# A change to a kernel

A Trainium2 kernel in Tile. Each change is traced through the code before it is run; then its result is given, and at the end why.

## The inputs

From the reference program:

~~~python
D_MODEL = 2048
BATCH = 1
SEQ = 256
DEPTH = 1
HEAD_DIM = 128
ATTN_HEADS = 8
ATTN_KV_HEADS = 2
ATTN_GROUP = ATTN_HEADS // ATTN_KV_HEADS
WINDOW = 128
ATTN_BLOCK = 128
N_BUCKETS = 32
MAX_DISTANCE = 128
DN_HEADS = 8
DN_KEY_DIM = 128
DN_VAL_DIM = 128
CONV_WIDTH = 5
DN_CHUNK = 64
MIX_WIDTH = ATTN_HEADS * HEAD_DIM + DN_HEADS * DN_VAL_DIM
PEER_HEADS = 8
PEER_NKEYS = 128
PEER_EXPERTS = PEER_NKEYS * PEER_NKEYS
PEER_QDIM = 256
PEER_HALF = PEER_QDIM // 2
PEER_TOPK = 16
PEER_BLOCK = 128
DEEPNORM_ALPHA = (2.0 * DEPTH) ** 0.25
DEEPNORM_BETA = (8.0 * DEPTH) ** -0.25
LN_EPS = 1e-5
RMS_EPS = 1e-6
SPLIT_SIZES = (ATTN_HEADS * HEAD_DIM, ATTN_KV_HEADS * HEAD_DIM, ATTN_KV_HEADS * HEAD_DIM,
               DN_HEADS * DN_KEY_DIM, DN_HEADS * DN_KEY_DIM, DN_HEADS * DN_VAL_DIM, DN_HEADS * DN_VAL_DIM,
               2 * DN_HEADS, 2 * DN_HEADS)
IN_WIDTH = int(sum(SPLIT_SIZES))
SPLIT_POINTS = tuple(int(c) for c in np.cumsum(SPLIT_SIZES)[:-1])
def setup_inputs(seed: int = 0) -> dict:
    key = jax.random.key(seed)
    ks = jax.random.split(key, 17)
    f32 = jnp.float32
    nrm = lambda k, shape, scale: jax.random.normal(k, shape, f32) * scale
    x = nrm(ks[0], (BATCH, SEQ, D_MODEL), 1.0)
    w_in = nrm(ks[1], (DEPTH, D_MODEL, IN_WIDTH), D_MODEL ** -0.5)
    conv_w = nrm(ks[2], (DEPTH, CONV_WIDTH, CONV_CH), CONV_WIDTH ** -0.5)
    a_log = jnp.log(jax.random.uniform(ks[3], (DEPTH, 2, DN_HEADS), f32, 1.0, 16.0))
    dt = jnp.exp(jax.random.uniform(ks[4], (DEPTH, 2, DN_HEADS), f32, math.log(1e-3), math.log(1e-1)))
    dt_bias = dt + jnp.log(-jnp.expm1(-dt))
    dn_norm_w = 1.0 + nrm(ks[5], (DEPTH, DN_VAL_DIM), 0.02)
    attn_sink = nrm(ks[6], (DEPTH, ATTN_HEADS), 0.5)
    rel_bias = nrm(ks[7], (N_BUCKETS, ATTN_HEADS), 0.5)
    w_out = nrm(ks[8], (DEPTH, MIX_WIDTH, D_MODEL), MIX_WIDTH ** -0.5 * DEEPNORM_BETA)
    ln1_g = 1.0 + nrm(ks[9], (DEPTH, D_MODEL), 0.02)
    ln1_b = nrm(ks[10], (DEPTH, D_MODEL), 0.02)
    peer_wq = nrm(ks[11], (DEPTH, D_MODEL, PEER_HEADS * PEER_QDIM), D_MODEL ** -0.5)
    peer_keys = nrm(ks[12], (DEPTH, 2, PEER_NKEYS, PEER_HALF), PEER_HALF ** -0.5)
    peer_u = nrm(ks[13], (DEPTH, PEER_EXPERTS, D_MODEL), D_MODEL ** -0.5)
    peer_v = nrm(ks[14], (DEPTH, PEER_EXPERTS, D_MODEL), DEEPNORM_BETA * PEER_HEADS ** -0.5)
    ln2_g = 1.0 + nrm(ks[15], (DEPTH, D_MODEL), 0.02)
    ln2_b = nrm(ks[16], (DEPTH, D_MODEL), 0.02)
    return {"x": x, "w_in": w_in, "conv_w": conv_w, "a_log": a_log, "dt_bias": dt_bias,
            "dn_norm_w": dn_norm_w, "attn_sink": attn_sink, "rel_bias": rel_bias, "w_out": w_out,
            "ln1_g": ln1_g, "ln1_b": ln1_b, "peer_wq": peer_wq, "peer_keys": peer_keys,
            "peer_u": peer_u, "peer_v": peer_v, "ln2_g": ln2_g, "ln2_b": ln2_b}
def setup_inputs(seed=0):
    import zlib
    import numpy as np
    out = dict(_drawn_inputs(seed))
    spreads = {}
    factors = {'dn_norm_w': 7.108, 'attn_sink': 41.436, 'ln2_g': 7.541, 'ln2_b': 7.966, 'rel_bias': 4.424}
    for name, (base, spread) in spreads.items():
        noise = np.random.default_rng([zlib.crc32(name.encode()), seed]).standard_normal(out[name].shape)
        drawn = base * np.exp(spread * noise) if base else spread * noise
        out[name] = __import__('jax').numpy.asarray(drawn.astype(out[name].dtype))
    for name, factor in factors.items():
        out[name] = (out[name] * factor).astype(out[name].dtype)
    return out
~~~

## The kernel

This version passes the check below. Parts that the changes do not touch are left out, as marked.

~~~python
# ... lines 1 to 3 stand in the diff
from concourse import mybir
F32 = mybir.dt.float32
F32R = mybir.dt.float32r
BF16 = mybir.dt.bfloat16
F16 = mybir.dt.float16
U32 = mybir.dt.uint32
I32 = mybir.dt.int32
AF = mybir.ActivationFunctionType
ALU = mybir.AluOpType
AX = mybir.AxisListType
PSUM = bass.MemoryType.PSUM
DRAM = bass.MemoryType.DRAM
P = 128
T = 256
TB = 2
D = 2048
# ... lines 20 to 23 left out
ALPHA = 2.0 ** 0.25
# ... lines 25 to 28 left out
GATE = 2.0 ** 14
NJ = 128
JH = 64
AHEAD = 200
ORDER = [0, 1, 4, 5, 2, 6, 7, 3]
LAST = {3: 0, 6: 4, 7: 7}
GROUP = 8
XP = [(0, 1), (1, 3), (4, 4), (8, 4), (12, 4)]
WAV = [(0, 1), (1, 3), (4, 3), (7, 3), (10, 3), (13, 3)]
WARM = 12
WARM1 = 10
UP = 2
DECAYS = {(1, 1): (2, 3), (2, 1): (3, 4), (3, 1): (4, 5), (3, 4): (5, 6), (4, 1): (6, 8)}
EXPS = {(2, 4): (2, 4), (4, 4): (4, 8)}
DEEP = 8
LATE = 4
# ... lines 45 to 50 stand in the diff
    nc = tc.nc
    show = dbg or (lambda *_: None)
    ctx = ExitStack()
    with ctx:
        base = ctx.enter_context(tc.tile_pool(name="base", bufs=1))
        stm = ctx.enter_context(tc.tile_pool(name="stm", bufs=2))
        sml = ctx.enter_context(tc.tile_pool(name="sml", bufs=2))
        psum = ctx.enter_context(tc.tile_pool(name="psum", bufs=4, space=PSUM))
        dram = ctx.enter_context(tc.tile_pool(name="dram", bufs=1, space=DRAM))
        def gps():
            t = psum.tile([P, 512], F32, tag="g", name="gps", bufs=2)
            return t
        turn = [False, 0]
        def fps():
            turn[1] += turn[0]
            return (gps, sps)[turn[1] % 2]()
        def cps():
            t = psum.tile([P, 512], F32, tag="c", name="cps", bufs=4)
            return t
        def sps():
            t = psum.tile([P, 512], F32, tag="s", name="sps", bufs=2)
            return t
        def row(src):
            return bass.AP(tensor=src.tensor, offset=src.offset, ap=[[0, P], [1, D]])
        share = [128]
        depth = [stm, 4]
        def stream(src, w=512, into=None):
            n = src.shape[1]
            raw = stm.tile([P, 1024], F32, tag="raw", name="raw", bufs=3)
            nc.sync.dma_start(raw[:, :n], src)
            parts = []
            for c in range(0, n, w):
                if into:
                    hi, lo = (t[:, c // w] for t in into)
                else:
                    hi = depth[0].tile([P, 512], F32R, tag="hi", name="hi", bufs=depth[1])
                    lo = depth[0].tile([P, 512], F32R, tag="lo", name="lo", bufs=depth[1])
                m = w - share[0]
                with tc.high_priority(offset=AHEAD):
                    nc.scalar.activation(hi[:, :w], raw[:, c:c + w], AF.Copy)
                    nc.vector.tensor_sub(lo[:, :m], raw[:, c:c + m], hi[:, :m].bitcast(F32))
                    if m < w:
                        nc.gpsimd.tensor_sub(lo[:, m:w], raw[:, c + m:c + w], hi[:, m:w].bitcast(F32))
                parts.append((hi, lo))
            return parts
        def stationary(src):
            for half in range(2):
                parts = stream(src[half])
                for k in range(8):
                    hi, lo = parts[k // 4]
                    c = slice(k % 4 * P, k % 4 * P + P)
                    yield half * 8 + k, hi[:, c], lo[:, c]
        def block(src, m2):
            ps = fps()
            for kt, hi, lo in stationary(src):
                big = lambda s, e: nc.tensor.matmul(ps, hi, m2[:, kt].rearrange("p a t -> p (a t)"), start=s, stop=e)
                small = lambda: nc.tensor.matmul(ps[:, :T], lo, m2[:, kt, 0], start=False, stop=False)
# ... lines 108 to 114 left out
        def pieces(src, m2):
            ps = fps()
            for kt, hi, lo in stationary(src):
                for i, (w, s) in enumerate(((hi, 0), (hi, 1), (lo, 0))):
# ... lines 119 to 123 left out
        def narrow(src, m2):
            gen = pieces(src, m2)
            while True:
                try:
                    next(gen)
                except StopIteration as e:
                    return e.value
        def w_out_mms(acc, parts, p, first, last, tbs=(0, 1)):
            for c, (hi, lo) in enumerate(parts):
                for tb in tbs:
                    r = slice(tb * P, tb * P + P)
                    for j, (n, w) in enumerate(((0, hi), (0, lo), (1, hi))):
                        nc.tensor.matmul(acc[tb], mix2[:, p * 2 + c, n, r], w, start=first and c + j == 0,
                                         stop=last and c == 1 and j == 2)
        def w_out_quarter(q, acc):
            for p in ORDER:
                w_out_mms(acc, stream(a["w_out"][q, p]), p, p == ORDER[0], p == ORDER[-1])
                yield
        def gather(ps, out):
            tmp = uw.tile([P, T], F32, tag="tmp", name="tmp")
            nc.scalar.activation(tmp, ps[:, T:], AF.Copy)
            nc.vector.tensor_add(out, ps[:, :T], tmp)
        ident = base.tile([P, P], F32)
        nc.gpsimd.dma_start(ident, a["c_ident"])
        mhalf = base.tile([P, 4], F32)
        nc.vector.memset(mhalf, -0.5)
        def scales(st):
# ... lines 151 to 154 left out
            rs = sml.tile([P, 1], F32, tag="rs", name="rs")
            nc.gpsimd.tensor_tensor(rs, ve, mhalf[:, :1], op=ALU.pow)
            nb = sml.tile([P, 1], F32, tag="nb", name="nb")
            nc.vector.scalar_tensor_tensor(nb, mv[:, 0:1], -1.0, rs, op0=ALU.mult, op1=ALU.mult)
            return rs, nb, mv[:, 0:1]
        mpool = ctx.enter_context(tc.tile_pool(name="mpool", bufs=1))
        x2 = mpool.tile([P, KT, 2, T], F32R, tag="m2", name="x2")
        hnat_d = dram.tile([T, D], F32)
# ... lines 163 to 166 left out
        V = nc.vector
        G = nc.gpsimd
        with tc.tile_pool(name="mixp", bufs=1) as mixp:
            mix2 = mixp.tile([P, KT, 2, T], F32R)
            with tc.tile_pool(name="fc", bufs=1) as fc, tc.tile_pool(name="fw", bufs=2) as fw:
# ... lines 172 to 174 left out
                def load_x(k, n):
                    raw = big("xr").rearrange("p (k u) t -> p k (u t)", u=2)[:, :n]
                    nc.sync.dma_start(raw, a["xT"][:, k * T:(k + n) * T].rearrange("p (k t) -> p k t", t=T))
                    return k, n, raw
                def split_x(k, n, raw):
                    nc.scalar.activation(x2[:, k:k + n, 0], raw, AF.Copy)
                    nc.vector.tensor_sub(x2[:, k:k + n, 1], raw, x2[:, k:k + n, 0].bitcast(F32))
                rest = fw.tile([P, 512], BF16, tag="c2", name="rest", bufs=5)
                V.memset(rest, 0.0)
                pw = cps()
                for _ in range(WARM):
# ... lines 186 to 188 left out
                pav = [gps() for _ in range(TB)]
                share[0] = 0
                xs = [load_x(*XP[0])]
                for m, (k0, n) in enumerate(WAV):
                    if m < len(XP):
                        split_x(*xs[m])
                    parts = stream(a["w_av"][:, k0 * 288:(k0 + n) * 288], 288)
                    if m + 1 < len(XP):
                        xs.append(load_x(*XP[m + 1]))
                    for k, (hi, lo) in enumerate(parts):
                        kt = k0 + k
                        c = slice(0, 288)
                        for tb in range(TB):
                            r = slice(tb * P, tb * P + P)
                            nc.tensor.matmul(pav[tb][:, :288], x2[:, kt, 0, r], hi[:, c], start=kt == 0, stop=False)
                            nc.tensor.matmul(pav[tb][:, :288], x2[:, kt, 0, r], lo[:, c], start=False, stop=False)
                            nc.tensor.matmul(pav[tb][:, :288], x2[:, kt, 1, r], hi[:, c], start=False,
                                             stop=kt == KT - 1)
                for tb in range(TB):
                    V.tensor_copy(ba[:, tb], pav[tb][:, 256:288])
                    nc.scalar.activation(avs[:, tb].rearrange("p g d -> p (g d)"), pav[tb][:, :256], AF.Copy)
                share[0] = 128
# ... lines 211 to 234 left out
                nc.scalar.activation(beta, ba[:, :, 0:16], AF.Exp, scale=-1.0)
# ... lines 236 to 240 left out
                V.scalar_tensor_tensor(y, z, -1.0, z, op0=ALU.mult, op1=ALU.max)
                nc.scalar.activation(y, y, AF.Exp, scale=-1.0)
# ... lines 243 to 250 left out
                for k in (15, 13, 11, 9, 7, 5, 3):
                    V.scalar_tensor_tensor(p, p, 1.0 / k, s2, op0=ALU.add, op1=ALU.mult)
                V.scalar_tensor_tensor(p, p, 1.0, s, op0=ALU.add, op1=ALU.mult)
                V.tensor_scalar_max(z, z, 0.0)
                V.scalar_tensor_tensor(z, p, 2.0, z, op0=ALU.mult, op1=ALU.add)
                nc.scalar.activation(nea, nea, AF.Exp)
                g = gt("g")
                V.scalar_tensor_tensor(g, z, -1.0, b16(nea), op0=ALU.mult, op1=ALU.mult)
# ... lines 259 to 266 left out
                for i in range(2):
# ... lines 268 to 270 left out
                    pads.append(t)
                def decay(h):
                    pd = cps()
# ... lines 274 to 277 left out
                    for tb in range(TB):
                        for d in range(2):
                            m = tb * 2 + d
                            col = gc[:, tb, d * 8 + h:d * 8 + h + 1]
                            V.scalar_tensor_tensor(at[:, h, m], pd[:, m * P:m * P + P], col, negm[:, d],
                                                   op0=ALU.subtract, op1=ALU.add)
# ... lines 284 to 286 left out
                def decay_exp(h0, h1):
                    nc.scalar.activation(at[:, h0:h1], at[:, h0:h1], AF.Exp)
                    for h in range(h0, h1):
                        nc.scalar.activation(lm[:, h, 1::2], lm[:, h, 1::2], AF.Exp, scale=-1.0)
                split = lambda x: x.rearrange("p (b t) -> p b t", b=TB)
                m4 = lambda t: t.rearrange("p (b d) i -> p b d i", b=TB)
                def conv(i, h, out):
                    pad = pads[(h * 3 + i) % 2]
                    nc.scalar.activation(pad[:, 2:T + 2], narrow(a["wT"][10 + i * 8 + h], x2), AF.Copy)
                    ch = i * 8 + h
                    cv = fw.tile([P, T], F32, tag="t1", name="cv", bufs=8)
                    nc.scalar.activation(cv, pad[:, 0:T], AF.Copy, scale=cw[:, ch, 0:1])
                    for o in range(1, 5):
                        V.scalar_tensor_tensor(cv, pad[:, o:o + T], cw[:, ch, o:o + 1], cv,
                                               op0=ALU.mult, op1=ALU.add)
# ... lines 302 to 379 left out
                def chain(h):
# ... lines 381 to 384 left out
                    def flip(x):
                        pt = cps()
# ... lines 387 to 389 left out
                    def off(x, li):
                        pp = cps()
# ... lines 392 to 403 left out
                    nb = fw.tile([P, 1], F32, tag="nb", name="nb")
# ... lines 405 to 426 left out
                    for tb in range(TB):
                        nc.scalar.activation(kd[:, tb], ptk[:, tb * P:tb * P + P], AF.Copy,
                                             scale=ek[:, tb, tb * 8 + h:tb * 8 + h + 1])
# ... lines 430 to 453 left out
                    for tb in range(TB):
                        d = 1 - tb
                        nc.scalar.activation(ob[:, tb], pkq[:, tb, 1], AF.Copy,
                                             scale=eg[:, tb, d * 8 + h:d * 8 + h + 1])
                    yield
                    pv2 = cps()
                    for tb, y2 in enumerate((rb[:, 0], rv[:, 1])):
                        nc.tensor.matmul(pv2[:, tb * P:tb * P + P], xf[tb + 1], y2, start=True, stop=True)
                    V.tensor_copy(vn[:, 1], pv2[:, 0:P])
                    nc.scalar.activation(vn[:, 2], pv2[:, P:2 * P], AF.Copy, scale=brk[:, 1, 0:1])
                    yield
                    s3 = fw.tile([P, TB], F32, tag="s3", name="s3")
                    for tb in range(TB):
                        po = cps()
# ... lines 468 to 473 left out
                    G.tensor_tensor(s3, s3, ris[:, h, 1], op=ALU.mult)
                    V.tensor_scalar(s3, s3, 1.0 / (128 * 128), RMS_EPS, op0=ALU.mult, op1=ALU.add)
                    G.tensor_tensor(s3, s3, mhalf[:, :TB], op=ALU.pow)
                    V.scalar_tensor_tensor(s3, s3, QK_SCALE, rqs[:, h], op0=ALU.mult, op1=ALU.mult)
                    for tb in range(TB):
                        nc.scalar.activation(rv[:, tb], ob[:, tb], AF.Copy, scale=s3[:, tb:tb + 1])
# ... lines 480 to 483 left out
                def gate_block(h):
                    zt = fw.tile([P, T], F32, tag="zt", name="zt")
                    nc.scalar.activation(zt, narrow(a["wT"][34 + h], x2), AF.Silu)
                    nc.scalar.activation(mix2[:, 8 + h, 0], zt, AF.Copy)
                    G.tensor_sub(mix2[:, 8 + h, 1], zt, mix2[:, 8 + h, 0].bitcast(F32))
                def finish(h):
                    zt = fw.tile([P, T], F32, tag="zt", name="zt")
                    G.tensor_add(zt, mix2[:, 8 + h, 0].bitcast(F32), mix2[:, 8 + h, 1].bitcast(F32))
                    pot = cps()
                    for tb in range(TB):
                        nc.tensor.transpose(pot[:, tb * P:tb * P + P], rvs[:, h, tb], ident)
                    V.scalar_tensor_tensor(zt, pot[:, :T], nw, zt, op0=ALU.mult, op1=ALU.mult)
                    nc.scalar.activation(mix2[:, 8 + h, 0], zt, AF.Copy)
                    V.tensor_sub(mix2[:, 8 + h, 1], zt, mix2[:, 8 + h, 0].bitcast(F32))
                ka = fc.tile([P, KVH, T], F32)
                def key_block(kv):
                    nc.scalar.activation(ka[:, kv], narrow(a["wT"][8 + kv], x2), AF.Copy)
                def bias_table():
                    oneh = big("oneh").rearrange("p m i -> p (m i)")[:33, :511]
                    nc.gpsimd.dma_start(oneh, a["c_bucket"])
                    pf = cps()
# ... lines 505 to 508 left out
                    nc.gpsimd.dma_start(fw_d[:, :, :511], bass.AP(tensor=fd.tensor, offset=fd.offset,
                                                                  ap=[[511, AH], [0, P], [1, 511]]))
                def query_block(h):
                    qa = fw.tile([P, T], F32, tag="qa", name="qa")
                    ps = yield from pieces(a["wT"][h], x2)
                    nc.scalar.activation(qa, ps, AF.Copy)
                    yield
                    return qa
                def attend(h, qa):
                    bias = fw.tile([P, 384], F32, tag="bias", name="bias")
                    nc.gpsimd.dma_start(bias, bass.AP(tensor=fw_d.tensor, offset=fw_d.offset + h * P * 512 + 127,
                                                      ap=[[511, P], [1, 384]]))
                    kv = h // 4
                    pss = sps()
# ... lines 523 to 526 left out
                    for qb in range(TB):
                        c0 = (1 - qb) * P
                        V.scalar_tensor_tensor(sc[:, qb], psv[:, qb], QK_SCALE, bias[:, c0:c0 + T],
                                               op0=ALU.mult, op1=ALU.add)
                    mx = fw.tile([P, TB], F32, tag="mx", name="mx")
                    V.reduce_max(mx, sc, axis=AX.X)
                    V.tensor_scalar(mx, mx, sink[:, h:h + 1], -1.0, op0=ALU.max, op1=ALU.mult)
# ... lines 534 to 541 left out
                    for qb in range(TB):
                        nc.scalar.activation(sc[:, qb], sc[:, qb], AF.Copy, scale=den[:, qb:qb + 1])
                    yield
                    ppt = sps()
# ... lines 546 to 549 left out
                    pt = fw.tile([P, 2, T], F32, tag="pt", name="pt", bufs=1)
                    nc.scalar.activation(pt.rearrange("p k t -> p (k t)"), ppt, AF.Copy)
                    yield
                    po = sps()
                    for kb in range(2):
                        nc.tensor.matmul(po[:, :T], avs[:, kb, kv], pt[:, kb], start=kb == 0, stop=kb == 1)
                    nc.scalar.activation(mix2[:, h, 0], po[:, :T], AF.Copy)
                    V.tensor_sub(mix2[:, h, 1], po[:, :T], mix2[:, h, 0].bitcast(F32))
                    yield
                def pump(gen, n):
                    for _ in range(n):
                        next(gen, None)
                turn[0] = True
                preps = [prepare(h) for h in range(DH)]
                next(preps[0])
                pg = cps()
# ... lines 566 to 584 left out
                pgt = cps()
# ... lines 586 to 599 left out
                for h in range(DH + 1):
                    for n, i in enumerate((h, h, h - 1, h - 1, h)):
                        if 0 <= i < DH and (h or n):
                            next(preps[i], None)
# ... lines 604 to 609 left out
                share[0] = 256
                for h, n in enumerate((10, 6, 4, 3, 3, 2, 4)):
# ... lines 612 to 614 left out
                share[0] = 128
                def pairs():
                    for h in range(0, DH, 2):
                        for _ in zip(chain(h), chain(h + 1)):
# ... lines 619 to 624 left out
                def attention():
                    qa = yield from query_block(0)
                    for h in range(AH):
                        gen = attend(h, qa)
                        next(gen)
                        yield
                        if h + 1 < AH:
                            qa = yield from query_block(h + 1)
                        for _ in gen:
                            yield
                for k, _ in enumerate(attention()):
# ... lines 636 to 638 left out
                    if k == 6 * AH - 4:
                        accs = [[gps(), gps()]]
                        first = w_out_quarter(0, accs[0])
                    if 6 * AH - 4 <= k < 6 * AH - 1:
                        pump(first, 2)
                for _ in chains:
                    pass
                pump(first, 8)
            show("mix2", mix2.bitcast(F32))
            with tc.tile_pool(name="lnp", bufs=1) as lnp:
                hx = lnp.tile([P, TB, D], F32)
# ... lines 650 to 653 left out
                accs += [[cps(), cps()], [cps(), cps()], [sps(), sps()]]
                st = [lnp.tile([P, 4, 6], F32, name=f"st{tb}") for tb in range(TB)]
                h2 = mpool.tile([P, KT, 2, T], F32R, tag="m2", name="h2")
                def drain(tb, q):
                    c = slice(q * 512, q * 512 + 512)
                    V.scalar_tensor_tensor(hx[:, tb, c], hx[:, tb, c], ALPHA, accs[q][tb], op0=ALU.mult, op1=ALU.add)
# ... lines 660 to 665 left out
                def norm1(tb):
                    if tb:
                        pw = sps()
# ... lines 669 to 671 left out
                    rs, nb, _ = scales(st[tb])
                    for q in range(4):
                        y = hx[:, tb, q * 512:q * 512 + 512]
                        nc.scalar.activation(y, y, AF.Identity, scale=rs, bias=nb)
                        pth = cps()
# ... lines 677 to 680 left out
                        for k in range(4):
                            kt = q * 4 + k
                            V.tensor_scalar(ht[:, k], pv4[:, k], gb1[:, 0, kt:kt + 1], gb1[:, 1, kt:kt + 1],
                                            op0=ALU.mult, op1=ALU.add)
                        o = lambda s: h2[:, q * 4:q * 4 + 4, s, tb * P:tb * P + P]
                        nc.scalar.activation(o(0), ht, AF.Copy)
                        V.tensor_sub(o(1), ht, o(0).bitcast(F32))
                    nc.gpsimd.dma_start(hnat_d[tb * P:tb * P + P], hx[:, tb])
                for _ in w_out_quarter(1, accs[1]):
                    pass
                drains(0)
                held = {}
                for n, _ in enumerate(w_out_quarter(2, accs[2])):
                    if n >= 8 - HOLD:
                        held[ORDER[len(held)]] = hold(ORDER[len(held)])
                drains(1)
                for tb in range(TB):
                    for n, p in enumerate(ORDER):
                        if p not in held:
                            held[p] = hold(p)
                        w_out_mms(accs[3], held[p], p, n == 0, n == 7, (tb,))
                    if tb == 0:
                        drains(2)
                    drain(tb, 3)
                    norm1(tb)
# ... lines 706 to 712 stand in the diff
        nc.gpsimd.dma_start(back, a["c_back"])
        one = up.tile([P, 2], F32)
        V.memset(one, 1.0)
        places = [up.tile([P, TB, JH], U32, name=f"places{h}") for h in range(2)]
        totals = up.tile([P, 4], F32)
        rows_d = [[dram.tile([NL, P + 1], F32, name=f"rows{h}{tb}") for tb in range(TB)] for h in range(2)]
        iota = up.tile([P, P], F16)
        nc.gpsimd.dma_start(iota, a["c_iota"])
        it = up.tile([P, T], F16)
        jt = up.tile([P, T], F16)
        gp = up.tile([P, 2, T], F16)
        twin = up.tile([P, P, 2], F16)
        V.tensor_copy(twin, iota[:, :, None].to_broadcast([P, P, 2]))
        iota16 = iota[:, None, :16].to_broadcast([P, 16, 16])
        rctx = ExitStack()
        deep = rctx.enter_context(tc.tile_pool(name="deep", bufs=1))
        uw = rctx.enter_context(tc.tile_pool(name="uwr", bufs=2))
        rt = rctx.enter_context(tc.tile_pool(name="rt", bufs=2))
# ... lines 731 to 738 left out
        def score(h, part, qt):
            if part == 0:
                scs[h] = [cps(), None]
# ... lines 742 to 745 left out
            if part == 1:
                sc = rt.tile([P, TB, 2, P], F32, tag="sc", name="sc", bufs=8)
                nc.scalar.activation(sc.rearrange("p a b c -> p (a b c)"), pss, AF.Copy)
                scs[h][1] = sc
        def top16(src, val, idx, w):
            V.max(val[:, 0:8], src)
            V.max_index(idx[:, 0:8], val[:, 0:8], src)
            V.match_replace(w, val[:, 0:8], src, -3.0e38)
            V.max(val[:, 8:16], w)
            V.max_index(idx[:, 8:16], val[:, 8:16], w)
        def route(h):
            sc = scs[h][1]
            for tb in range(TB):
                sv = rt.tile([P, 2, 16], F32, tag="sv", name="sv")
                si = rt.tile([P, 2, 16], U32, tag="si", name="si")
# ... lines 761 to 767 left out
                ti = rt.tile([P, 3, 16], U32, tag="ti", name="ti")
# ... lines 769 to 777 left out
                for part in range(2):
                    V.tensor_tensor(oh[:, part], ab[:, part, :, None].to_broadcast([P, 16, 16]), iota16,
                                    op=ALU.is_equal)
                    V.tensor_tensor(oh[:, part], oh[:, part], sf[:, part, None, :].to_broadcast([P, 16, 16]),
                                    op=ALU.mult)
                    V.tensor_reduce(rout[tb][part][:, h], oh[:, part], axis=AX.X, op=ALU.add)
                yield
        def gates(tb):
# ... lines 786 to 792 left out
            V.tensor_reduce(sm, gv, axis=AX.X, op=ALU.add)
            V.reciprocal(sm, sm)
            V.tensor_tensor(gv, gv, b8(sm[:, :, None]), op=ALU.mult)
            show(f"ri{tb}", rout[tb][0])
            show(f"rj{tb}", rout[tb][1])
            show(f"rg{tb}", gv)
            pr = cps()
            for n in range(3):
                nc.tensor.transpose(pr[:, n * P:n * P + P], rout[tb][n].rearrange("p h s -> p (h s)"), ident)
            r = slice(tb * P, tb * P + P)
# ... lines 803 to 805 left out
            V.tensor_scalar_mul(gp[:, 0, r], pg, GATE)
            V.scalar_tensor_tensor(gp[:, 1, r], pg, GATE, gp[:, 0, r], op0=ALU.mult, op1=ALU.subtract)
        def spread(stage):
            j0 = JH if stage else 0
            for t0 in range(0, T, 8):
                pgm = cps()
                pair = lambda x, n: x.rearrange("p (g u) -> p g u", u=2)[:, :, None, :].to_broadcast([P, 4, n, 2])
                ts = slice(t0, t0 + 8)
                oa = uw.tile([P, 4, P, 2], F16, tag="oa", name="oa", bufs=1)
                V.tensor_tensor(oa, twin[:, None].to_broadcast([P, 4, P, 2]), pair(it[:, ts], P), op=ALU.is_equal)
                ob = uw.tile([P, 4, JH, 2], F16, tag="obb", name="obb")
                V.tensor_tensor(ob, twin[:, None, j0:j0 + JH].to_broadcast([P, 4, JH, 2]), pair(jt[:, ts], JH),
                                op=ALU.is_equal)
                gb = uw.tile([P, 2, 4, JH, 2], F16, tag="gb", name="gb")
                for n in range(2):
                    V.tensor_tensor(gb[:, n], ob, pair(gp[:, n, ts], JH), op=ALU.mult)
                for t in range(8):
# ... lines 823 to 832 stand in the diff
        def u_block(j):
            ps = block(a["u"][j], h2)
# ... lines 835 to 880 stand in the diff
                for part in range(2):
                    q = q_block(h, part)
                    if last:
                        score(*last)
                    last = q
                    yield
            for j in range(NJ):
                u_block(j)
                if j == 0:
                    score(*last)
                done[0] = j + 1
                yield
        done = [0]
        turn[:] = True, 0
        share[0] = 256
        work = blocks()
        next(work), next(work), next(work)
        depth[:] = deep, DEEP
        for h in range(8):
            for n, _ in enumerate(route(h)):
                if n != 3:
                    next(work)
        for tb in range(TB):
            gates(tb)
            next(work)
        rctx.close()
# ... lines 907 to 980 stand in the diff
                    nc.sync.dma_start(tail[:, n], hnat_d[n * P:n * P + P]) if k == 0 else None
                    yield
                for n in range(2, 4):
                    nc.sync.dma_start(tail[:, n], row(a["ln2" if k else "ln1"][n - 2]))
                    yield
                if k == 0:
                    for n, op in ((2, ALU.mult), (3, ALU.add)):
                        for c in range(0, D, 1024):
                            nc.gpsimd.tensor_tensor(tail[:, 0:2, c:c + 1024], tail[:, 0:2, c:c + 1024],
# ... lines 990 to 1005 stand in the diff
                nc.scalar.activation(y, y, AF.Identity, scale=rs, bias=nb[0])
                nc.gpsimd.tensor_tensor(y, y, g, op=ALU.mult)
                nc.gpsimd.tensor_tensor(y, y, b, op=ALU.add)
# ... lines 1009 to 1044 stand in the diff
    f = np.float32
    tri = np.stack([r <= c, r >= c], 1).astype(f)
    neg = np.where(tri > 0, f(0), f(NEG)).astype(f)
    lvl = np.stack([((r // (2 * b) == c // (2 * b)) & (r // b > c // b)).astype(f) for b in (32, 64)]
                   + [(r // 32 == c // 32).astype(f)], 1)
    return tri, neg, lvl
def _bucket():
    oh = np.zeros((33, 511), np.float32)
    for n in range(511):
        rel = n - 255
        d = abs(rel)
        if d > 128:
            oh[32, n] = 1.0
        else:
            k = d if d < 8 else min(15, 8 + sum(d >= t for t in (12, 16, 23, 32, 46, 64, 91)))
# ... lines 1060 to 1064 left out
def layout(inputs):
    import ml_dtypes
    i = {k: np.asarray(v) for k, v in inputs.items()}
    x = i["x"].reshape(T, D)
# ... lines 1069 to 1073 left out
    r = {
# ... lines 1075 to 1081 left out
        "ln1": np.stack([i["ln1_g"].reshape(D), i["ln1_b"].reshape(D)]),
# ... lines 1083 to 1085 left out
        "u": i["peer_u"][0].reshape(P, NJ, 2, KT // 2, P).transpose(1, 2, 4, 3, 0).reshape(NJ, 2, P, 1024),
        "v": i["peer_v"][0],
        "c_strict": np.triu(np.ones((P, P), np.float32), 1),
        "c_back": (NL - 1 - np.arange(JH)[None, :] * P - np.arange(P)[:, None]).astype(np.float32),
        "ln2": np.stack([i["ln2_g"].reshape(D), i["ln2_b"].reshape(D)]),
# ... lines 1091 to 1098 left out
def kernel(**inputs):
    import concourse.bacc as _bacc
    import concourse.tile as _tile
    from concourse.bass_utils import run_bass_kernel_spmd as _run
# ... lines 1103 to 1106 left out
    a["out"] = nc.dram_tensor("out", (T, D), F32, kind="ExternalOutput").ap()
# ... lines 1108 to 1110 left out
    return r.results[0]["out"].reshape(1, T, D)
~~~

## The check

Each version is built for the chip and then run in the instruction-level simulator with its race detector on. The run must end, and the outputs must be finite and agree with the reference within bounds. A version can fail by a data race, a semaphore race, a deadlock, NaN or inf, wrong values, a read of memory that it has not written, or a refusal by the build. The simulator fills memory that was never written with NaN and refuses most reads of bytes that still belong to an earlier tile. Tile gives a tile its slot at its first write; tiles of one tag take their slots in the order in which the code first writes them, while other ready work may be reordered; a deadlock over slots is found when the kernel is built.

## Change 1, to the kernel above

~~~diff
--- before.py
+++ after.py
@@ -1,3 +1,4 @@
+from collections import deque
 from contextlib import ExitStack
 import numpy as np
 import concourse.bass as bass
@@ -45,6 +46,9 @@
 HOLD = 4
 CAP = 40
 NL = JH * P
+READY = 35
+MIX = 38
+SMALL = 8
 CUTS = [[(0, 512, 0), (1024, 1536, 1), (512, 1024, 0), (1536, 2048, 1)],
         [(1664, 2048, 1), (0, 640, 0), (640, 1280, 0), (1280, 1664, 0)]]
 def build(tc, a, dbg=None):
@@ -706,7 +710,7 @@
         show("hnat", hnat_d)
         up = ctx.enter_context(tc.tile_pool(name="up", bufs=1))
         slots = []
-        slot = lambda j: slots[j // JH][:, j % JH, :, :P]
+        cell = lambda h, j, tb: slots[h][:, j, tb] if h else slots[0][tb][:, j]
         strict = up.tile([P, P], F32)
         nc.gpsimd.dma_start(strict, a["c_strict"])
         back = up.tile([P, JH], F32)
@@ -823,10 +827,11 @@
                     for n in range(2):
                         nc.tensor.matmul(pgm[:, t * JH:t * JH + JH], oa[:, t // 2, :, t % 2],
                                          gb[:, n, t // 2, :, t % 2], start=n == 0, stop=n == 1)
-                dst = slots[stage][:, :, t0 // P, t0 % P:t0 % P + 8]
+                c = slice(t0 % P, t0 % P + 8)
+                dst = slots[1][:, :, t0 // P, c] if stage else slots[0][t0 // P][:, :, c]
                 pvw = pgm.rearrange("p (t j) -> p j t", t=8)
                 if stage:
-                    V.tensor_scalar_mul(dst, pvw, 1 / GATE)
+                    nc.scalar.activation(dst, pvw, AF.Copy, scale=1 / GATE)
                 else:
                     V.scalar_tensor_tensor(dst, pvw, 1 / GATE, dst, op0=ALU.mult, op1=ALU.mult)
                 yield
@@ -835,46 +840,118 @@
             act = uw.tile([P, T], F32, tag="act", name="act")
             gather(ps, act)
             if j < JH:
-                nc.scalar.activation(slot(j), act.rearrange("p (b t) -> p b t", b=TB), AF.Gelu)
+                for tb in range(TB):
+                    nc.scalar.activation(cell(0, j, tb)[:, :P], act[:, tb * P:tb * P + P], AF.Gelu)
             else:
                 nc.scalar.activation(act, act, AF.Gelu)
-                nc.gpsimd.tensor_tensor(slot(j), slot(j), act.rearrange("p (b t) -> p b t", b=TB), op=ALU.mult)
+                both = slots[1][:, j - JH, :, :P]
+                (V if light[0] else nc.gpsimd).tensor_tensor(both, both, act.rearrange("p (b t) -> p b t", b=TB),
+                                                            op=ALU.mult)
                 for tb in range(TB):
-                    place(1, tb, j - JH)
-        def new_slots(h, pool):
-            t = pool.tile([P, JH, TB, P + 1], F32, name=f"slots{h}")
-            nc.gpsimd.iota(t[:, :, :, P].bitcast(I32), [[1, JH], [0, TB]], base=h * JH, channel_multiplier=NJ)
-            slots.append(t)
+                    todo[2].append((1, tb, j - JH))
+        light = [False]
+        todo = [deque(), deque(), deque()]
+        def number(t, h, n):
+            nc.gpsimd.iota(t.bitcast(I32), [[1, JH], [0, n]] if n > 1 else [[1, JH]], base=h * JH,
+                           channel_multiplier=NJ)
         def place(h, tb, j):
             d = nc.gpsimd.indirect_dma_start(
                 out=rows_d[h][tb], out_offset=bass.IndirectOffsetOnAxis(ap=places[h][:, tb, j:j + 1], axis=0),
-                in_=slots[h][:, j, tb], in_offset=None)
+                in_=cell(h, j, tb), in_offset=None)
             tc.declare_no_dep(d.ins, group=f"rows{h}{tb}", reason="each row of a list is written once")
             tc.add_to_no_dep_group(f"rows{h}{tb}", d.ins)
+        def send(n, kinds=(0, 1, 2)):
+            for _ in range(n):
+                q = next((todo[k] for k in kinds if todo[k]), None)
+                if q is None:
+                    return
+                place(*q.popleft())
         def positions(h, tb):
             used = up.tile([P, JH], F32, tag="used", name="used")
             for j0 in range(0, JH, 8):
-                V.tensor_reduce(used[:, j0:j0 + 8], slots[h][:, j0:j0 + 8, tb, :P], axis=AX.X,
-                                op=ALU.max, apply_absolute_value=True)
+                src = slots[1][:, j0:j0 + 8, tb, :P] if h else slots[0][tb][:, j0:j0 + 8, :P]
+                V.tensor_reduce(used[:, j0:j0 + 8], src, axis=AX.X, op=ALU.max, apply_absolute_value=True)
                 yield
             V.tensor_single_scalar(used, used, 0.0, op=ALU.not_equal)
-            pc = cps()
+            pc = sps()
             nc.tensor.matmul(pc[:JH, 0:2], used, one, start=True, stop=True)
             cnt = up.tile([JH, 1], F32, tag="cnt", name="cnt")
             V.tensor_copy(cnt, pc[:JH, 0:1])
-            pp = cps()
+            pp = sps()
             nc.tensor.matmul(pp[:, :JH], strict, used, start=True, stop=False)
             nc.tensor.matmul(pp[:, :JH], cnt.to_broadcast([JH, P]), strict[:JH, :JH], start=False, stop=True)
             gap = up.tile([P, JH], F32, tag="gap", name="gap")
             V.scalar_tensor_tensor(gap, used, 1.0, back, op0=ALU.subtract, op1=ALU.mult)
             V.tensor_tensor(places[h][:, tb], pp[:, :JH], gap, op=ALU.subtract)
             n = h * 2 + tb
-            pt = cps()
+            pt = sps()
             nc.tensor.matmul(pt[:, 0:2], cnt.to_broadcast([JH, P]), one[:JH], start=True, stop=True)
             V.tensor_copy(totals[:, n:n + 1], pt[:, 0:1])
             yield
-        sctx = [ExitStack()]
-        new_slots(0, sctx[0].enter_context(tc.tile_pool(name="sp0", bufs=1, side="right")))
+        sctx = [ctx.enter_context(ExitStack()) for _ in range(2)]
+        slots.append([None, None])
+        for tb in (1, 0):
+            t = sctx[1 - tb].enter_context(tc.tile_pool(name=f"sp0{tb}", bufs=1, side="right")).tile(
+                [P, JH, P + 1], F32, name=f"slots0{tb}")
+            number(t[:, :, P], 0, 1)
+            slots[0][tb] = t
+        acc = [None, None]
+        experts = a["v"]
+        def rows_of(w, src, n):
+            t = w["pool"].tile([P, 2, P + 1], F32, tag="w", name="w", bufs=w["w"])
+            nc.sync.dma_start(t[:, :n], src.rearrange("(c p) d -> p c d", p=P))
+            wh = w["pool"].tile([P, 2, P], F32R, tag="wh", name="wh")
+            wl = w["pool"].tile([P, 2, P], F32R, tag="wl", name="wl")
+            nc.scalar.activation(wh[:, :n], t[:, :n, :P], AF.Copy)
+            V.tensor_sub(wl[:, :n], t[:, :n, :P], wh[:, :n].bitcast(F32))
+            return t, wh, wl
+        def fetch(w, t, c):
+            raw = w["pool"].tile([P, D], F32, tag="vraw", name="vraw", bufs=w["raw"])
+            nc.gpsimd.indirect_dma_start(
+                out=raw, out_offset=None, in_=experts,
+                in_offset=bass.IndirectOffsetOnAxis(ap=t[:, c, P:P + 1].bitcast(U32), axis=0))
+            return raw
+        def halves(w, raw):
+            m = w["cols"]
+            for c0 in range(0, D, m):
+                if w["split"]:
+                    hi = w["pool"].tile([P, m], F32R, tag="vhi", name="vhi", bufs=w["split"])
+                    lo = w["pool"].tile([P, m], F32R, tag="vlo", name="vlo", bufs=w["split"])
+                else:
+                    hi = stm.tile([P, m], F32R, tag="hi", name="hi", bufs=4)
+                    lo = stm.tile([P, m], F32R, tag="lo", name="lo", bufs=4)
+                with tc.high_priority(offset=AHEAD):
+                    nc.scalar.activation(hi, raw[:, c0:c0 + m], AF.Copy)
+                    V.tensor_sub(lo, raw[:, c0:c0 + m], hi.bitcast(F32))
+                for n in range(m // 512):
+                    r = slice(n * 512, n * 512 + 512)
+                    yield c0 // 512 + n, hi[:, r], lo[:, r]
+        def add(out, wh, wl, parts, first, last):
+            for n, hi, lo in parts:
+                for i, (x, y) in enumerate(((wh, hi), (wh, lo), (wl, hi))):
+                    nc.tensor.matmul(out[n], x, y, start=first and i == 0, stop=last and i == 2)
+        kit = [None]
+        def value_sum(h, tb, first, last):
+            ahead = deque()
+            def request():
+                for c0 in range(0, CAP, 2):
+                    with tc.high_priority(offset=AHEAD):
+                        w = kit[0]
+                        t, wh, wl = rows_of(w, rows_d[h][tb][c0 * P:(c0 + 2) * P], 2)
+                    for c in range(2):
+                        with tc.high_priority(offset=AHEAD):
+                            raw = fetch(w, t, c)
+                        ahead.append((w, raw, wh[:, c], wl[:, c]))
+                        yield
+            req = request()
+            for _ in range(kit[0]["raw"] - 1):
+                next(req)
+            yield
+            for c in range(CAP):
+                next(req, None)
+                w, raw, wh, wl = ahead.popleft()
+                add(acc[tb], wh, wl, halves(w, raw), first and c == 0, last and c == CAP - 1)
+                yield
         def blocks():
             last = None
             for h in range(8):
@@ -907,74 +984,88 @@
         depth[:] = stm, 4
         uctx = ExitStack()
         uw = uctx.enter_context(tc.tile_pool(name="uw", bufs=2))
-        sctx.append(ExitStack())
-        new_slots(1, sctx[1].enter_context(tc.tile_pool(name="sp1", bufs=1)))
-        share[0] = 0
-        for _ in spread(1):
-            for _ in range(2):
-                if done[0] < JH:
-                    next(work)
-        for tb in range(TB):
-            for _ in positions(1, tb):
-                pass
+        sp1 = uctx.enter_context(tc.tile_pool(name="sp1", bufs=1))
+        t = sp1.tile([P, JH, TB, P + 1], F32, name="slots1")
+        number(t[:, :, :, P], 1, TB)
+        slots.append(t)
+        share[0] = 128
+        extra = []
+        def more(n):
+            for _ in range(n):
+                for g in extra:
+                    next(g, None)
+        for n, _ in enumerate(spread(1)):
+            if done[0] < JH:
+                next(work)
+                more(1)
+            if n % 16 == 15:
+                extra.append(positions(1, n // 16))
         while done[0] < JH:
             next(work)
-        extra = []
-        for n, _ in enumerate(spread(0)):
-            next(work, None)
-            if n % 2:
-                next(work, None)
-            for g in extra:
-                next(g, None)
-            if n % 16 == 15:
-                def lists(tb=n // 16):
-                    yield from positions(0, tb)
-                    for j in range(JH):
-                        place(0, tb, j)
-                        if j % 4 == 3:
-                            yield
-                extra.append(lists())
-        for _ in work:
-            for g in extra:
-                next(g, None)
-        for g in extra:
-            for _ in g:
-                pass
-        for c in sctx[::-1]:
-            c.close()
+            more(1)
+        share[0] = 0
+        sp = spread(0)
+        vs = va = None
+        for b in range(NJ - JH):
+            next(work)
+            if b < 16 or 20 <= b < 36:
+                next(sp)
+            if b < 16:
+                more(1)
+            if b == 15:
+                more(JH // 8)
+                extra.append(positions(0, 0))
+            if 16 <= b < 20:
+                light[0] = True
+                more(2)
+            if b == 19:
+                more(2)
+                todo[0].extend((0, 0, j) for j in range(JH))
+            if b == 35:
+                for _ in sp:
+                    pass
+                extra.append(positions(0, 1))
+            if 36 <= b < 40:
+                more(2)
+            if b == 39:
+                more(2)
+                todo[1].extend((0, 1, j) for j in range(JH))
+            if b < 20:
+                if b >= 8:
+                    send(3)
+            elif b < READY:
+                send(5)
+            else:
+                send(6)
+            if b == READY:
+                while todo[0]:
+                    send(1, (0,))
+                sctx[1].close()
+                vs = sctx[1].enter_context(tc.tile_pool(name="vs", bufs=2, side="right"))
+                kit[0] = dict(pool=vs, w=2, raw=3, split=0, cols=512)
+                va = value_sum(0, 0, True, False)
+                next(va)
+            if b == MIX:
+                acc[0] = [cps() for _ in range(4)]
+            if b >= MIX:
+                next(va, None)
+                if b % 2:
+                    next(va, None)
+        for _ in va:
+            send(2)
+        acc[1] = [gps(), gps(), sps(), sps()]
+        vb = value_sum(0, 1, True, False)
+        next(vb)
+        for _ in range(SMALL):
+            next(vb)
+            send(8)
+        while any(todo):
+            send(1)
         uctx.close()
-        show("slots0", slots[0])
-        show("slots1", slots[1])
         vw = ctx.enter_context(tc.tile_pool(name="vw", bufs=2))
+        kit[0] = dict(pool=vw, w=4, raw=4, split=3, cols=1024)
         tail = mpool.tile([P, 4, D], F32, tag="m2", name="tail")
-        acc = [[cps() for _ in range(4)], [gps(), gps(), sps(), sps()]]
         st = [vw.tile([P, 4, 6], F32, name=f"st{tb}", bufs=1) for tb in range(TB)]
-        experts = a["v"]
-        def rows_of(h, tb, src, n):
-            w = vw.tile([P, 4, P + 1], F32, tag="w", name="w", bufs=4)
-            nc.sync.dma_start(w[:, :n], src.rearrange("(c p) d -> p c d", p=P))
-            wh = vw.tile([P, 4, P], F32R, tag="wh", name="wh")
-            wl = vw.tile([P, 4, P], F32R, tag="wl", name="wl")
-            nc.scalar.activation(wh[:, :n], w[:, :n, :P], AF.Copy)
-            V.tensor_sub(wl[:, :n], w[:, :n, :P], wh[:, :n].bitcast(F32))
-            return w, wh, wl
-        def values(w, c):
-            raw = vw.tile([P, D], F32, tag="vraw", name="vraw", bufs=4)
-            nc.gpsimd.indirect_dma_start(
-                out=raw, out_offset=None, in_=experts,
-                in_offset=bass.IndirectOffsetOnAxis(ap=w[:, c, P:P + 1].bitcast(U32), axis=0))
-            hi = vw.tile([P, D], F32R, tag="vhi", name="vhi", bufs=3)
-            lo = vw.tile([P, D], F32R, tag="vlo", name="vlo", bufs=3)
-            for c0 in range(0, D, 1024):
-                r = slice(c0, c0 + 1024)
-                nc.scalar.activation(hi[:, r], raw[:, r], AF.Copy)
-                V.tensor_sub(lo[:, r], raw[:, r], hi[:, r].bitcast(F32))
-            return hi, lo
-        def add(out, wh, wl, hi, lo, first, last):
-            for n in range(4):
-                r = slice(n * 512, n * 512 + 512)
-                for i, (x, y) in enumerate(((wh, hi), (wh, lo), (wl, hi))):
-                    nc.tensor.matmul(out[n], x, y[:, r], start=first and i == 0, stop=last and i == 2)
         def load_tail():
             for k in range(2):
                 for n in range(2):
@@ -990,16 +1081,7 @@
                                                     tail[:, n:n + 1, c:c + 1024].to_broadcast([P, TB, 1024]), op=op)
                     for _ in range(16):
                         yield
-        tails = load_tail()
-        def value_sum(tb):
-            for h in range(2):
-                for c0 in range(0, CAP, 4):
-                    w, wh, wl = rows_of(h, tb, rows_d[h][tb][c0 * P:(c0 + 4) * P], 4)
-                    for c in range(4):
-                        hi, lo = values(w, c)
-                        add(acc[tb], wh[:, c], wl[:, c], hi, lo, h + c0 + c == 0, h == 1 and c0 + c == CAP - 1)
-                        next(tails, None)
-        def finish_columns(tb, c0, c1, rs, nb, pool):
+        def finish_columns(tb, k, c0, c1, rs, nb, pool):
             y = tail[:, tb, c0:c1]
             g, b = tail[:, 2, c0:c1], tail[:, 3, c0:c1]
             if pool:
@@ -1009,36 +1091,46 @@
             else:
                 V.scalar_tensor_tensor(y, y, nb[1], g, op0=ALU.subtract, op1=ALU.mult)
                 V.scalar_tensor_tensor(y, y, rs, b, op0=ALU.mult, op1=ALU.add)
-            (nc.scalar if tb and pool else nc.sync).dma_start(a["out"][tb * P:tb * P + P, c0:c1], y)
-        def finish_rows(tb):
+            (nc.scalar if k and pool else nc.sync).dma_start(a["out"][tb * P:tb * P + P, c0:c1], y)
+        def finish_rows(tb, k):
             for n in range(4):
                 y = tail[:, tb, n * 512:n * 512 + 512]
                 V.scalar_tensor_tensor(y, y, ALPHA, acc[tb][n], op0=ALU.mult, op1=ALU.add)
                 V.bn_stats(st[tb][:, n], y)
             rs, nb, mu = scales(st[tb])
-            for c0, c1, pool in CUTS[tb]:
-                finish_columns(tb, c0, c1, rs, (nb, mu), pool)
-        def overflow():
+            for c0, c1, pool in CUTS[k]:
+                finish_columns(tb, k, c0, c1, rs, (nb, mu), pool)
+        over = up.tile([P, 1], I32, name="over")
+        def any_over():
             most = up.tile([P, 1], F32, name="most")
             V.reduce_max(most, totals, axis=AX.X)
-            over = up.tile([P, 1], I32, name="over")
             V.tensor_single_scalar(over, most, CAP * P + 0.5, op=ALU.is_gt)
+        def fallback():
             rv = nc.values_load(over[0:1, 0:1], min_val=0, max_val=1)
             with tc.If(rv > 0):
+                for _ in load_tail():
+                    pass
                 for tb in range(TB):
                     for h in range(2):
                         with tc.For_i(CAP * P, NL, P) as c:
-                            w, wh, wl = rows_of(h, tb, rows_d[h][tb][bass.ds(c, P)], 1)
-                            hi, lo = values(w, 0)
-                            add(acc[1], wh[:, 0], wl[:, 0], hi, lo, True, True)
-                            for n in range(4):
-                                y = tail[:, tb, n * 512:n * 512 + 512]
-                                V.scalar_tensor_tensor(y, acc[1][n], 1 / ALPHA, y, op0=ALU.mult, op1=ALU.add)
-        value_sum(0)
-        overflow()
-        finish_rows(0)
-        value_sum(1)
-        finish_rows(1)
+                            t, wh, wl = rows_of(kit[0], rows_d[h][tb][bass.ds(c, P)], 1)
+                            raw = fetch(kit[0], t, 0)
+                            add(acc[tb], wh[:, 0], wl[:, 0], halves(kit[0], raw), False, True)
+                for k, tb in enumerate((1, 0)):
+                    finish_rows(tb, k)
+        tails = load_tail()
+        def tick(gen):
+            for _ in gen:
+                next(tails, None)
+        tick(vb)
+        tick(value_sum(1, 1, False, True))
+        any_over()
+        vc = value_sum(1, 0, False, True)
+        next(vc)
+        finish_rows(1, 0)
+        tick(vc)
+        finish_rows(0, 1)
+        fallback()
 def _masks():
     i = np.arange(P)
     r, c = i[:, None], i[None, :]
~~~

### Trace

1. Hunks in order.
 - Import of `deque`; constants `READY=35`, `MIX=38`, `SMALL=8`.
 - `slot` becomes `cell`: half 0 is two tiles [P,64,129], half 1 stays [P,64,2,129].
 - `spread`: the new `dst`; stage 1 evacuates PSUM on ScalarE.
 - `u_block`: two Gelu writes for j<64; for j>=64 the product runs on Pool or DVE, and placing goes into `todo[2]`.
 - New helpers `number`, `send`, `fetch`, `halves`; `rows_of`, `add`, `value_sum` are rewritten; `positions` moves from tag "c" to "s".
 - `sctx` holds right-side pools `sp01`, `sp00`; `sp00` later gives way to `vs`.
 - A new schedule over 64 blocks, an early `acc[0]`, then `acc[1]`, `kit` switched to `vw`, tile 1 finished before tile 0, `fallback` redone.

2. Shapes. `slots[0][t0 // P][:, :, c]` is [P,64,8], as is `pgm` viewed `p j t`. For stage 1, `slots[1][:, :, t0 // P, c]` is also [P,64,8]. ScalarE may read PSUM as fp32, and the output is fp32 SBUF. `cell(0,j,tb)` is [P,129] and `cell(1,j,tb)` is [P,129], one row each for the scatter. `number(t[:, :, P], 0, 1)` has pattern [[1,64]] over [P,64]; for half 1 it is [[1,64],[0,2]] over [P,64,2]. Column 128 is written before any scatter reads it, and products touch only `:P`.

3. Which tile does `sctx[1].close()` free? The loop `for tb in (1, 0)` puts tb=1 in `sctx[0]` and tb=0 in `sctx[1]`, so `sp00` is on top of the right stack and is the one freed. `vs` needs t 2*1032=2064, wh and wl 2*2*1024=4096, vraw 3*8192=24576, in all 30736 bytes against 64*129*4=33024 freed. Padding adds under 100 bytes. It fits.

4. Other space. Half 0 takes 2*33024=66048, the old sum. `vw`: t 4*1032, wh/wl 4096, vraw 32768, vhi/vlo 6*4096=24576, about 65.6 KB plus small `st`. The closed `uctx` returned 66048 for `slots1` plus roughly 12 KB of `oa`, `obb`, `gb`, `act`, `tmp`. The old `vw` was far larger. The right side now retains 33024+30736, less than the 66048 already held beside `uctx`.

5. Is slots0[0] still to be scattered when it is closed? `todo[0]` gets 64 entries at b=19. `send(3)` there takes 3, `send(5)` from b=20 takes 61 in 13 trips, so it is empty at b=32. At b=35 `while todo[0]` also guards. The close is behind every reader in code, and the later tiles depend on its release.

6. Are positions ready before their first send? `positions` needs 9 `next` calls: 8 reductions, then the tail computing `places`. Half 1: the number of blocks done before `spread(1)` depends on lines left out of `route`. In the worst case `more(1)` at b=0..8 gives nine calls, and at b=8 `more(1)` precedes `send(3)`, so the ninth has run. (0,0): appended at b=15; b=16..19 give 8, the extra `more(2)` gives 10, then `todo[0]` is filled. (0,1): appended at b=35; b=36..39 give 8+2, then `todo[1]` is filled.

7. If few `more` calls fell inside `spread(1)`, two half-1 generators could interleave on `used`, one buffer. The second tile's first write would wait for the first's release, but the first's remaining reductions do not depend on the second. They are ready and can be scheduled ahead: no cycle.

8. Is the gate data complete? `spread(0)` has 32 steps. b=0..15 covers t0=0..120, all of tb 0, before `positions(0, 0)`. b=20..35 covers the rest, and `for _ in sp` at 35 ends it. Gelu for j<64 is complete since `while done[0] < JH` ends first. `work` has exactly 64 blocks left for 64 trips, and `spread(1)` precedes j=64.

9. DRAM lists: a read placed before a write in code would see unwritten rows. `va` reads rows00 from b=35, with all 64 columns scattered. `vb` reads rows01 after `va`: `todo[1]`, filled at b=39, empties at six per trip by b=49. Lists of half 1 are read only after `while any(todo): send(1)`. The no-dependency group covers writers of one list, not `rows_of`, so the read waits for the scatters. That flush also precedes `uctx.close()`, which frees `slots1`.

10. PSUM. Tag "c" has 4 banks. The last user before `acc[0]` is `pgm` of `spread(0)`, ended at b=35; `acc[0]` comes at b=38. `positions` on b=36..39 uses "s", shared with `fps`, every use short. `acc[0]` is None at b=35, but `next(va)` then only primes two requests. `acc[1]` takes g,g,s,s after the last u block. Nothing asks for `cps` later.

11. Accumulation. For each bank n, `start=first and i == 0` with first only at c=0 clears once. `va` never stops; `vc` continues with start=False on the same banks, which no other matmul wrote. `vb` and (1,1) pair likewise on `acc[1]`. As the Trainium skill's PSUM page states, a matmul without `first_mm` adds where the bit is set, so both halves sum.

12. Slots of `vs`: raw=3. Prime requests 0,1; at c=0 request 2, at c=2 request 4 reuses the slot of wh0, last read by c=1. Clean. `vb` has issued 10 requests after `SMALL=8`, so request 10 is a c0 boundary and takes the new kit; each entry carries its own `w`.

13. Slots of `vw`, raw=4, `wh` bufs 2: is there a cycle? Prime 0,1,2; c=0 issues 3; c=1 issues 4, whose third `wh` comes in code before the matmuls of c=1 that read the first. That write waits for those matmuls. They need vhi/vlo from `raw`, already fetched, in other tags and independent of the new `wh`. The conversion is ready work that the scheduler may put first, so the wait resolves. This is the tightest slot pattern in the change.

14. stm "hi"/"lo", 4 buffers, are shared by `stream` and `halves`. Both are 512 wide, and each pair is consumed by matmuls that follow directly without needing a later pair. No cycle.

15. Tail. `load_tail` yields 4+16+4, or 40 if the wait is per op. Ticks before `finish_rows(1, 0)`: 32 from `vb`, 40 or more from (1,1). All of `tail` is written, including the ln2 reload. `tail` takes tag "m2" after the last reader of `h2`.

16. Fallback. `over` is written by `any_over` before `values_load`. If taken, the code reloads `tail`, issues further sums with start=False into the banks of both tiles, and normalises and stores both tiles again. Generators inside the If are run out with their high-priority blocks closed. The same kinds of instruction stood in the old If, apart from the reload of `tail`, the normalisation and the stores.

17. Weighing. Riskiest new access: early reads of `rows_d[0][0]` and reuse of `sp00` bytes at b=35, closed by `while todo[0]: send(1, (0,))`. Next is the `wh` pair in step 13, closed by independence of the conversions. No traced step yields a failure; some risk stays in left-out `route` yields and in the larger If. The forecast is a pass.

Verdict before the run: it passes the check (chance of passing: 81 in 100).

### Result

The version passed the check.

## Why change 1 passed

A near version read memory that it had not written, or went out of bounds:

~~~text
RuntimeError: Attempt to read data for sbuf tensor places1_6161 (id: 882) accessed memory that's potentially conflicting with
  - mix2_85 (line 174, 
~~~

From that version to this one:

~~~diff
--- before.py
+++ after.py
@@ -1032,5 +1032,5 @@
                 todo[1].extend((0, 1, j) for j in range(JH))
             if b < 20:
-                if b >= 4:
+                if b >= 8:
                     send(3)
             elif b < READY:
~~~

The delicate place is the first scatter of a half 1 list. `place` takes its row offsets from `places[h][:, tb, j:j + 1]`, and only the last stretch of `positions` writes them: eight calls make the reductions, and the ninth writes `places`. The second generator is appended at n=31, after the last `more(1)` of `spread(1)`. How many calls it gets in `while done[0] < JH` depends on left-out yields. In the block loop `more(1)` runs at each b below 16 and stands before `send`, so b=0 to 8 alone makes nine calls. `if b >= 8` is therefore the earliest gate that holds whatever came before.

With `b >= 4` the loop has made only five calls. The `send(3)` there takes (1,0,0), (1,1,0) and (1,0,1). The message reports a read of `places1` over bytes that still belong to `mix2`, so its write had not come first. The tb=1 offsets are the likely ones, with at most three calls made beforehand; the message names half 1 by the tile name `places1`, but not the tb. The deciding rule comes from the code and the message: a read emitted before the write has no write to wait for.

On a chip. No chip run of this version is shown, and a pass in the simulator leaves that open.

The trace in hindsight. The forecast was right. Step 6 decided it: "at b=8 `more(1)` precedes `send(3)`, so the ninth has run", exactly the margin the near version lost. The counts hold: `todo[0]` empties at b=32, `todo[1]` at b=49, and `vs` takes 30736 bytes. Step 17 named the rows lists and the freed tile as riskiest, while the near fault lay at the gate of step 6. Steps 6 and 7 touch left-out yields; step 6 avoids needing them. Steps 7 and 13 lean on a guess about scheduling; the pass shows the `wh` order builds, and that `used` builds in the order this kernel has. The taken fallback of step 16 is not run as far as the result shows.

To carry over. When generators fill an index tile and a separate queue consumes it, count the calls up to the writing stretch with zero credit for earlier loops, and check that the first send follows that call in code order.
